# A change to a kernel

A Trainium2 kernel in Tile for eight cores. Each change is traced through the code before it is run; then its result is given, and at the end why.

## The inputs

From the reference program:

~~~python
D_MODEL = 1024
BATCH = 1
SEQ = 256
DEPTH = 2
CHUNK = 64
N_A = DEPTH // 2
N_B = DEPTH - N_A
D_FF = 2816
GMLP_WIDTH = 4 * D_MODEL
GMLP_HALF = GMLP_WIDTH // 2
GMLP_WINDOW = 128
GMLP_GROUPS = 8
GMLP_GROUP_DIM = GMLP_HALF // GMLP_GROUPS
N_HEADS = 16
HEAD_DIM = D_MODEL // N_HEADS
LEFT_CHUNKS = 8
BAND = (LEFT_CHUNKS + 1) * CHUNK
LEFT_PAD = LEFT_CHUNKS * CHUNK
MAX_REL = 4 * CHUNK
N_REL = (CHUNK - 1) + MAX_REL + 1
ALPHA = (2.0 * DEPTH) ** 0.25
BETA = (8.0 * DEPTH) ** -0.25
LN_EPS = 1e-5
N_MOD = 9
kernel_name = "hybrid_gmlp_yoco_chunk_attention_encoder"
_drawn_inputs = setup_float32
def setup_float32(seed: int = 0) -> dict:
    key = jax.random.key(0)
    ks = jax.random.split(key, 24)
    D = D_MODEL
    f32 = jnp.float32
    nrm = lambda k, shape: jax.random.normal(k, shape, dtype=f32)
    v_scale = jnp.concatenate([jnp.ones((D,), f32), jnp.full((D,), BETA, f32)])
    return {
        "x": nrm(ks[0], (BATCH, SEQ, D)),
        "c": nrm(ks[1], (BATCH, D)),
        "w_ada": nrm(ks[2], (DEPTH, D, N_MOD * D)) * (0.1 * D ** -0.5),
        "b_ada": nrm(ks[3], (DEPTH, N_MOD * D)) * 0.01,
        "ln_g": 1.0 + 0.01 * nrm(ks[4], (DEPTH, 3, D)),
        "ln_b": 0.01 * nrm(ks[5], (DEPTH, 3, D)),
        "ffn_gu": nrm(ks[6], (DEPTH, 2, D, 2 * D_FF)) * D ** -0.5,
        "ffn_down": nrm(ks[7], (DEPTH, 2, D_FF, D)) * (BETA * D_FF ** -0.5),
        "gmlp_w_in": nrm(ks[8], (N_A, D, GMLP_WIDTH)) * D ** -0.5,
        "gmlp_b_in": 0.01 * nrm(ks[9], (N_A, GMLP_WIDTH)),
        "gmlp_ln_g": 1.0 + 0.01 * nrm(ks[10], (N_A, GMLP_HALF)),
        "gmlp_ln_b": 0.01 * nrm(ks[11], (N_A, GMLP_HALF)),
        "gmlp_w_s": nrm(ks[12], (N_A, GMLP_GROUPS, GMLP_WINDOW, GMLP_WINDOW)) * (0.5 * GMLP_WINDOW ** -0.5),
        "gmlp_b_s": 1.0 + 0.01 * nrm(ks[13], (N_A, GMLP_GROUPS, GMLP_WINDOW)),
        "gmlp_w_out": nrm(ks[14], (N_A, GMLP_HALF, D)) * (BETA * GMLP_HALF ** -0.5),
        "w_ada_kv": nrm(ks[15], (D, 2 * D)) * (0.1 * D ** -0.5),
        "b_ada_kv": 0.01 * nrm(ks[16], (2 * D,)),
        "w_kv": nrm(ks[17], (D, 2 * D)) * D ** -0.5 * v_scale[None, :],
        "attn_w_q": nrm(ks[18], (N_B, D, D)) * D ** -0.5,
        "attn_rel_bias": 0.5 * nrm(ks[19], (N_B, N_HEADS, N_REL)),
        "attn_w_o": nrm(ks[20], (N_B, D, D)) * (BETA * D ** -0.5),
    }
def setup_float32(seed=0):
    import zlib
    import numpy as np
    out = dict(_drawn_inputs(seed))
    spreads = {}
    factors = {'b_ada': 8.0,
     'gmlp_b_in': 8.0,
     'gmlp_ln_g': 64.0,
     'gmlp_ln_b': 64.0,
     'gmlp_b_s': 54.774,
     'w_ada_kv': 5.077,
     'b_ada_kv': 27.216,
     'attn_rel_bias': 4.599}
    for name, (base, spread) in spreads.items():
        noise = np.random.default_rng([zlib.crc32(name.encode()), seed]).standard_normal(out[name].shape)
        drawn = base * np.exp(spread * noise) if base else spread * noise
        out[name] = __import__('jax').numpy.asarray(drawn.astype(out[name].dtype))
    for name, factor in factors.items():
        out[name] = (out[name] * factor).astype(out[name].dtype)
    return out
def setup_inputs():
    return {k: jnp.asarray(v).astype(jnp.bfloat16) for k, v in setup_float32(0).items()}
~~~

## The kernel

This version passes the check below. Parts that the changes do not touch are left out, as marked.

~~~python
import concourse.bass as bass
from concourse import mybir
F32 = mybir.dt.float32
F32R = mybir.dt.float32r
BF16 = mybir.dt.bfloat16
ALU = mybir.AluOpType
ACT = mybir.ActivationFunctionType
AX = mybir.AxisListType
C8 = ("core_a", "core_b", "hbm")
ALPHA = (2.0 * 2) ** 0.25
EPS = 1e-5
CS = (0, 128, 224)
FF = 352
ORDER = """
mod0 A:rstd,mm0,mm1,rbc,e0,e1,mm2 vec mA A:f0,f1,e2 sx0 A:f2 w4 vec2 own0 w2 rA1 g0 pa0 pb0 A:d01,d2,evac tx1 w5 mod1 sx1
B:rstd,mm0,mm1,rbc,e0,e1,mm2 late rA2 own1 B:f0,f1 A:res,sum B:e2,f2 A:zs B:d01,d2 A:z B:evac A:q lg:5 pg A:rstd,gv pg2
B:res,sum,zs mB gelu B:z,q A:gvst,gu B:rstd rB1 g1 A:gu2,gvar pa1 fo1.0 B:gv,gvst,gu lg:8 pb1 A:gvn B:gu2 A:gus fo1.1 rB2 B:gvar
A:gd,evac g2 B:gvn A:res,sum B:gus A:zs,z,q pa2 B:gd,evac,res A:rstd,mm0 lg:13 A:mm1,rbc silu B:sum A:e0,e1,mm2,f0 fo2.0 pb2 fo2.1
B:zs A:f1,e2 fo2.2 A:f2,d01 mC B:z,q A:d2,evac B:rstd rC1 rC2 B:mm0 A:res B:mm1,rbc A:sum B:e0 A:zs B:e1,mm2 g3 A:z,q B:f0,f1,e2
A:rstd,mm0 lg:18 B:f2,d01,d2 pa3 fo3.0 pb3 A:mm1 B:evac A:rbc B:res A:e0,e1,mm2 fo3.1 fo3.2 B:sum A:f0,f1 B:zs,z,q A:e2,f2,d01
B:rstd,mm0,mm1,rbc,e0,e1,mm2 pkv A:d2 B:f0 A:evac mD B:f1,e2,f2 kv0 kv1 rD1 rD2 B:d01,d2 A:res,sum B:evac,res g4 A:zs,z,q B:sum
exp B:zs A:rstd B:z,q A:aq lg:14 A:rbc B:rstd,aq A:aqf B:rbc pa4 fo4.0 pb4 A:as0 B:aqf A:as1,at0 B:as0,as1 A:at1,ao B:at0,at1
A:aoT B:ao A:ad,evac B:aoT,ad A:res B:evac,res A:sum g5 A:zs,z,q B:sum,zs A:rstd,mm0 lg:1 B:z,q pa5 B:rstd A:mm1 silu2 A:rbc B:mm0
A:e0,e1 B:mm1,rbc fo5.0 pb5 fo5.1 fo5.2 A:mm2,f0 B:e0,e1,mm2 A:f1,e2 B:f0,f1 A:f2 B:e2,f2 A:d01,d2,evac,res B:d01,d2,evac,res
A:sum,zs,z,q B:sum,zs,z,q A:rstd B:rstd A:out B:out
"""
def input_shard_spec():
    return {
        "ffn_down": (None, None, C8, None),
        "gmlp_ln_g": (None, C8),
        "gmlp_ln_b": (None, C8),
        "gmlp_w_s": (None, C8, None, None),
        "gmlp_b_s": (None, C8, None),
        "gmlp_w_out": (None, C8, None),
        "attn_w_q": (None, None, C8),
        "attn_rel_bias": (None, C8, None),
        "attn_w_o": (None, C8, None),
    }
def kernel(tc, ins, outs):
    nc = tc.nc
    out = outs[0]
    G = [list(range(8))]
    with tc.sbuf_pool(name="sb", bufs=1) as sb, tc.sbuf_pool(name="wk", bufs=1) as wk, tc.psum_pool(
        name="pa", bufs=5
    ) as pa, tc.psum_pool(name="pb", bufs=1) as pb:
        cnt = [0]
        def T(shape, dt, name="t"):
            cnt[0] += 1
            return sb.tile(shape, dt, name=f"{name}_{cnt[0]}")
        def R(shape, dt, slot):
            return sb.tile(shape, dt, name="slot_" + slot)
        def K(shape, dt, name, h="x"):
            return wk.tile(shape, dt, name=f"k_{name}_{h}")
        def P():
            return pa.tile([128, 512], F32, name="mm")
        def PS(h="x", shape=(128, 512), dt=F32):
            return pb.tile(list(shape), dt, name=f"st_{h}")
        queue, depth, holding = [], [4], [False]
        held, gate = [], []
        def dma(out, in_):
# ... lines 61 to 64 left out
            if gate:
                tc.add_manual_dep(
# ... lines 67 to 71 left out
            if len(queue) >= depth[0]:
                tc.add_manual_dep(
# ... lines 74 to 84 left out
        def small(out, in_):
            later.append((out, in_))
        def held_small(out, in_):
            held.append(lambda: nc.sync.dma_start(out=out, in_=in_))
        def rows(dst, r, ap, n):
            small(dst[r : r + n, :], ap.rearrange("(q p) -> q p", p=128))
        ones = T([128, 128], F32, "ones")
        nc.gpsimd.memset(ones[:], 1.0)
        identf = T([128, 128], F32, "identf")
        nc.gpsimd.affine_select(out=identf[:], in_=ones[:], pattern=[[-1, 128]], compare_op=ALU.is_equal, fill=0.0,
                                base=0, channel_multiplier=1)
        ident = T([128, 128], BF16, "ident")
        nc.vector.tensor_copy(ident[:], identf[:])
        identm = T([128, 128], BF16, "identm")
        nc.vector.tensor_scalar(identm[:], identf[:], -1.0 / 1024, None, ALU.mult)
        anti = T([128, 128], BF16, "anti")
# ... lines 101 to 105 left out
        on16 = T([128, 128], BF16, "on16")
        nc.vector.memset(on16[:], 1.0)
        mean16 = T([128, 1], BF16, "mean16")
# ... lines 109 to 112 left out
        RBT = {}
# ... lines 114 to 120 left out
        def table(func):
            nc.scalar.activation(dummy[:], nhalf[:], func)
        r1 = T([128, 128], BF16, "r1")
        r2 = T([128, 128], BF16, "r2")
        r3 = T([128, 128], BF16, "r3")
        xt = T([128, 2, 1024], BF16, "xt")
        def vec(eng, dst, r, ap, n):
            eng.dma_start(out=dst[r : r + n, :], in_=ap.rearrange("(q p) -> q p", p=128))
# ... lines 129 to 145 left out
        def load_gu(l, i):
            wg = R([128, 8, 2, FF], BF16, "gu00" if l + i == 2 else f"gu{l}{i}")
            src = ins["ffn_gu"][l, i].rearrange("(k p) n -> p k n", p=128)
            for k in range(0, 8, 2):
                for t in range(2):
                    dma(wg[:, k : k + 2, t, :], src[:, k : k + 2, bass.ds(pid * FF + t * 2816, FF)])
            return wg
        def load_dn(l, i):
            wd = R([128, 3, 1024], BF16, "dn00" if l + i == 2 else f"dn{l}{i}")
            dsrc = ins["ffn_down"][l, i]
            if l + i == 2:
                for q in range(2):
                    dma(wd[0:32, 2, q * 512 : (q + 1) * 512], zeros[0][0:32])
            else:
                nc.vector.memset(wd[0:32, 2, :], 0.0)
            for c in range(2):
                dma(wd[:, c, :], dsrc[c * 128 : c * 128 + 128])
            dma(wd[32:128, 2, :], dsrc[256:352])
            return wd
        WG, WD = {}, {}
# ... lines 166 to 173 left out
        w_in = T([128, 8, 2, 256], BF16, "win")
# ... lines 175 to 180 left out
        ws = T([128, 128], BF16, "ws")
# ... lines 182 to 204 left out
        w_kv = T([128, 8, 2, 128], BF16, "wkv")
# ... lines 206 to 209 left out
        w_q = T([128, 8, 128], BF16, "wq")
        for k in range(0, 8, 4):
            dma(w_q[:, k : k + 4], ins["attn_w_q"][0].rearrange("(k p) n -> p k n", p=128)[:, k : k + 4])
        rb = T([128, 2, 256], BF16, "rb")
# ... lines 214 to 220 left out
        WO = []
        def load_o():
            WO.append(R([128, 1, 1024], BF16, "ada0"))
            dma(WO[0][:, 0, :], ins["attn_w_o"][0])
# ... lines 225 to 227 left out
        def X(name, shape, dt):
            plan[name] = T(shape, dt, "rx")
# ... lines 230 to 248 left out
        ET = mybir.EngineType
        order = tc.manual_schedule(engines={ET.PE, ET.Activation, ET.DVE, ET.Pool, ET.SP})
        with tc.collective(replica_groups=G, shared_outs=[plan[n][:] for n in names], sems=len(names)) as cc, order:
            sem = dict(zip(names, cc.sems))
            def bcast(name, src):
                dst = plan[name]
                d = dst[:, :, 0 : src.shape[-1]]
                cc.remote_dma_broadcast_einops(d, src, remote_sem=sem[name], repeat="R p f -> S p R f")
                cc.wait_inc(sem[name], 16, acquire=[d])
                return dst
            def bias_column(name, key):
                nc.gpsimd.tensor_copy(plan[name][:, :, 128:129], B[key][:].unsqueeze(2))
            def a2a(name, src):
                dst = plan[name]
                cc.remote_dma_broadcast_einops(dst[:], src, remote_sem=sem[name], rearrange="R P S F -> S P R F")
                cc.wait_inc(sem[name], 16, acquire=[dst[:]])
                return dst
            pr = PS("x", (128, 128), BF16)
            nc.tensor.transpose(pr[:, 0:80], r1[0:80, :], ident[0:80, 0:80])
            ca = T([128, 8], BF16, "ca")
            nc.scalar.activation(ca[:], pr[:, 0:8], ACT.Silu)
            c1 = T([128, 72], F32, "c1")
            nc.vector.tensor_copy(c1[:], pr[:, 8:80])
# ... lines 272 to 274 left out
            def sum_x(h):
                nc.scalar.activation(junk[:], xt[:, h, :], ACT.Copy, scale=ALPHA / 8, accum_out=sx[:, h : h + 1])
# ... lines 277 to 279 left out
            def warm(n):
                scratch = PS() if n else None
                for _ in range(n):
                    nc.tensor.matmul(scratch[:], lhsT=ident[:], rhs=wsrc[:], start=True, stop=True)
            def filler():
                scratch = P()
                nc.tensor.matmul(scratch[:], lhsT=ident[:], rhs=wsrc[:], start=True, stop=True)
            def modmm(ps, o0, w, nq, q0=0):
                for q in range(nq):
                    for k in range(8):
                        nc.tensor.matmul(ps[:, o0 + q : o0 + q + 1], lhsT=w[:, k, (q0 + q) * 128 : (q0 + q + 1) * 128], rhs=ca[:, k : k + 1],
                                         start=k == 0, stop=k == 7)
            psx = []
            def transpose_x(h):
                ps = [pa.tile([128, 4, 128], BF16, name="mm") for _ in range(2)]
                for k in range(8):
                    nc.tensor.transpose(ps[k // 4][:, k % 4, :], xt[:, h, k * 128 : (k + 1) * 128], ident[:])
                psx.append(ps)
            xo = T([128, 2, 128], BF16, "xo")
            transpose_x(0)
            ps = PS()
# ... lines 301 to 310 left out
            def modulate(h):
                for k in range(4):
                    nc.vector.tensor_scalar(h0[h][:, k, :], psx[h][0][:, k, :], M0[:, 8 + k : 9 + k], M0[:, k : k + 1], ALU.mult, ALU.add)
                    c = 4 + k
                    nc.scalar.activation(h0[h][:, c, :], psx[h][1][:, k, :], ACT.Identity, scale=M0[:, 8 + c : 9 + c], bias=M0[:, c : c + 1])
            def own_x(h):
                nc.vector.tensor_copy(xo[:, h], xt[:, h, bass.ds(pidv * 128, 128)])
                p = PS()
                nc.tensor.matmul(p[:, 0:128], lhsT=xo[:, h, :], rhs=ident[:], start=True, stop=True)
                nc.scalar.activation(ax[h][:], p[:, 0:128], ACT.Copy, scale=ALPHA)
            MOD = T([128, 18, 8], F32, "MOD")
            cv = T([128, 128], F32, "cv")
            own = T([128, 12], F32, "own")
            ga16 = T([128, 6], BF16, "ga16")
            SB = T([128, 6], F32, "SB")
            lg = cv[:, 0:48].rearrange("p (n c) -> p n c", c=8)
            lb = cv[:, 48:96].rearrange("p (n c) -> p n c", c=8)
            A, B, GB = {}, {}, {}
            def vectors():
                pc = PS("x", (128, 2, 128), BF16)
                nc.tensor.transpose(pc[:, 0, 0:100], r3[0:100, :], ident[0:100, 0:100])
                nc.tensor.transpose(pc[:, 1, 0:104], r2[0:104, :], ident[0:104, 0:104])
                nc.vector.tensor_copy(cv[:, 0:100], pc[:, 0, 0:100])
                nc.vector.tensor_copy(c2[:], pc[:, 1, 0:104])
            def vectors2():
                nc.vector.tensor_copy(own[:], cv[:, 0:96].rearrange("p (m c) -> p m c", c=8)[:, :, bass.ds(pidv, 1)].rearrange("p m o -> p (m o)"))
                a5 = T([128, 1], F32, "A5")
                nc.vector.tensor_copy(a5[:], own[:, 5:6])
                A[5] = a5
                nc.vector.tensor_scalar(ga16[:], own[:, 0:6], ALPHA / 8, None, ALU.mult)
                lbs = T([128, 6], F32, "lbs")
                nc.vector.reduce_sum(lbs[:], lb, axis=AX.X)
                p = PS()
                nc.tensor.matmul(p[:, 0:6], lhsT=ones[:], rhs=lbs[:], start=True, stop=True)
                nc.vector.tensor_scalar(SB[:], p[:, 0:6], ALPHA / 8, None, ALU.mult)
                nc.vector.tensor_scalar(own[:], own[:], ALPHA, None, ALU.mult)
            def mods(group):
                w, q0, nq, cc_, c0, m0_ = {"A": (ada1, 0, 3, c1, 16, 0), "B": (ada1, 3, 4, c1, 40, 3), "C": (ada2, 0, 3, c2, 0, 9),
                                           "D": (ada2, 3, 6, c2, 24, 12)}[group]
                ps = PS()
                modmm(ps, 0, w[:].rearrange("p k q n -> p k (q n)"), nq, q0)
                ntot = nq
                if group == "B":
                    modmm(ps, 4, vkv, 2)
                    ntot = 6
                ms = T([128, ntot], F32, "ms")
                nc.vector.tensor_tensor(ms[:, 0:nq], ps[:, 0:nq], cc_[:, bass.ds(pidv * nq + c0, nq)], ALU.add)
                if group == "B":
                    nc.vector.tensor_tensor(ms[:, 4:6], ps[:, 4:6], c2[:, bass.ds(pidv * 2 + 88, 2)], ALU.add)
                r = bcast("mod" + group, ms[:])
                def rest(first=True, second=True):
                    if first:
                        receive()
                    if second:
                        derive()
                def receive():
                    nc.vector.tensor_copy(MOD[:, m0_ : m0_ + nq, :].rearrange("p m c -> p (m c)").rearrange("p (r q) -> p r q", r=8), r[:, :, 0:nq])
                    if group == "B":
                        nc.vector.tensor_copy(MOD[:, 7:9, :].rearrange("p m c -> p (m c)").rearrange("p (r q) -> p r q", r=8), r[:, :, 4:6])
                def derive():
                    cl = {"A": [(0, 0, 1)], "B": [(1, 1, 4), ("kv", 2, 7)], "C": [(2, 2, 9)], "D": [(3, 3, 12), (4, 4, 15)]}[group]
                    for key, n, j in cl:
                        a = T([128, 1], F32, "A")
                        b = T([128, 8], F32, "B")
                        b16 = T([128, 8], BF16, "B16")
                        nc.vector.scalar_tensor_tensor(a[:], MOD[:, j + 1, bass.ds(pidv, 1)], 1.0, lg[:, n, bass.ds(pidv, 1)], ALU.add, ALU.mult)
                        nc.vector.scalar_tensor_tensor(b[:], MOD[:, j + 1, :], 1.0, lb[:, n, :], ALU.add, ALU.mult)
                        nc.vector.tensor_tensor(b16[:], b[:], MOD[:, j, :], ALU.add)
                        A[key], B[key] = a, b16
                return rest
            later_part = {}
            def gates(n, nk, w):
# ... lines 383 to 387 left out
                GB[n] = gb
                pg = PS("x", (128, 8, 128), BF16)
                for k in range(8):
                    nc.tensor.transpose(pg[:, k, :], g16[:, k : k + 1].broadcast_to([128, 128]), ident[:])
                def part(q):
                    nc.scalar.activation(gb[:, q * 512 : (q + 1) * 512], pg[:, q * 4 : q * 4 + 4, :].rearrange("p a b -> p (a b)"), ACT.Copy)
                def fold(c):
                    t = w or WO[0]
                    nc.gpsimd.tensor_tensor(t[:, c, 512:1024], t[:, c, 512:1024], gb[:, 512:1024], ALU.mult)
                later_part[n] = part, fold
            def rstd(n, h, qr):
                v = K([128, 2], F32, "v1", h)
                nc.vector.reduce_sum(v[:], qr[:].rearrange("p r s -> p s r"), axis=AX.X)
                r = K([128, 1], F32, f"r{n % 2}", h)
                nc.gpsimd.tensor_tensor(r[:], v[:, 0:1], nhalf[:], ALU.pow)
                return r, v
            def start_st(n, h, r, v):
                st = K([128, 3], F32, "st3", h)
                nc.scalar.activation(st[:, 2:3], v[:, 1:2], ACT.Identity, scale=r[:], bias=SB[:, n : n + 1])
                return st
            def rstd_bc(n, h, r):
                pr = PS(h)
                nc.tensor.matmul(pr[:, 0:128], lhsT=r[:].bitcast(F32R).broadcast_to([128, 128]), rhs=identf[:].bitcast(F32R), start=True, stop=True)
                rbt = RBT[n % 2, h]
                nc.vector.tensor_copy(rbt[:, 0:128], pr[:, 0:128])
                return rbt
            def residual(n, h, z, rbt):
                xn = K([128, 128], F32, "xn", h)
                nc.vector.scalar_tensor_tensor(xn[:], z[:], own[:, n : n + 1], rbt[:, 0:128], ALU.mult, ALU.mult)
                nc.scalar.activation(ax[h][:], xn[:], ACT.Identity, bias=own[:, 6 + n : 7 + n])
            def down(pd, c, nk, lhs, rhs):
                for q in range(2):
                    nc.tensor.matmul(pd[q][:], lhsT=lhs, rhs=rhs(q), start=c == 0, stop=c == nk - 1)
            def finish(n, h, st, pd, post):
                ys = K([128, 8, 128], BF16, "ys", h)
                gb = GB[n]
                pv = [p[:].rearrange("p (a b) -> p a b", a=4) for p in pd]
                gv = gb[:].rearrange("p (a b) -> p a b", a=8)
                nc.vector.scalar_tensor_tensor(ys[:, 0:4], pv[0], 1.0, gv[:, 0:4], ALU.mult, ALU.mult, accum_out=st[:, 0:1])
                if n == 0:
                    nc.vector.scalar_tensor_tensor(ys[:, 4:8], pv[1], 1.0, gv[:, 4:8], ALU.mult, ALU.mult, accum_out=st[:, 1:2])
                else:
                    nc.scalar.activation(ys[:, 4:8], pv[1], ACT.Copy, accum_out=st[:, 1:2])
                sr = bcast(("s", n, h), st[:])
                yr = a2a(("y", n, h), ys[:])
                yield "evac"
                post()
                if n < 5:
                    bias_column(("z", n, h), n)
                if n == 2:
                    bias_column(("zk", h), "kv")
                yield "res"
                py = PS(h)
                nm = K([128, 1], BF16, "nm", h)
                with nc.allow_low_precision("mean"):
                    nc.vector.reduce_sum(nm[:], sr[:], axis=AX.XY)
                nc.tensor.matmul(py[:, 0:128], lhsT=identf[:].bitcast(F32R), rhs=ax[h][:].bitcast(F32R), start=True, stop=False)
                for r in range(8):
                    nc.tensor.matmul(py[:, 0:128], lhsT=yr[:, r, :], rhs=ident[:], start=False, stop=False)
                nc.tensor.matmul(py[:, 0:128], lhsT=nm[:].broadcast_to([128, 128]), rhs=identm[:], start=False, stop=True)
                yield "sum"
                zs = K([128, 128], BF16, "zs", h)
                nc.vector.tensor_scalar(zs[:], py[:, 0:128], A[n][:], None, ALU.mult)
                zr = bcast(("z", n, h), zs[:])
                yield "zs"
                z = K([128, 128], BF16, "z", h)
                nc.scalar.activation(z[:], py[:, 0:128], ACT.Copy)
                z2 = K([128, 128], BF16, "z2", h)
                nc.scalar.activation(z2[:], py[:, 0:128], ACT.Square)
                if n == 2:
                    zk = K([128, 128], BF16, "zk", h)
                    nc.vector.tensor_scalar(zk[:], py[:, 0:128], A["kv"][:], None, ALU.mult)
                pq = PS(h)
                nc.tensor.matmul(pq[:, 1:2], lhsT=z[:], rhs=ga16[:, n : n + 1], start=True, stop=True)
                nc.tensor.matmul(pq[:, 0:1], lhsT=z2[:], rhs=mean16[:], start=True, stop=True)
                yield "z"
                sq = K([128, 2], F32, "sq", h)
                nc.vector.tensor_tensor(sq[:], pq[:, 0:2], eps2[:], ALU.add)
                qr = bcast(("q", n, h), sq[:])
                if n == 2:
                    at["zk", h] = bcast(("zk", h), zk[:])
                yield "q"
                return z, zr, qr
            def ffn(n, l, i, h, z, zr, qr):
# ... lines 472 to 476 left out
                def mm(c):
                    pg = P()
                    w = 128 if n == 0 else 129
                    for t in range(2):
                        for k in range(8):
                            i = nc.tensor.matmul(pg[:, t * w : (t + 1) * w], lhsT=wg[:, k, t, CS[c] : CS[c] + 128], rhs=zr[:, k, 0:w],
                                             start=k == 0, stop=k == 7)
                    mark(i)
                    return pg
                sg, t2 = {}, {}
                def epi1(c, pg):
                    sg[c] = K([128, 128], F32, f"sg{c}", h)
                    if n == 0:
                        t2[c] = pg[:, 128:256]
                        nc.scalar.activation(sg[c][:], pg[:, 0:128], ACT.Silu)
                    else:
                        t = K([128, 2, 129], F32, f"t2{c}", h)
                        nc.vector.tensor_tensor(t[:], pg[:, 0:258].rearrange("p (a b) -> p a b", a=2),
                                                rbt[:].unsqueeze(1).broadcast_to([128, 2, 129]), ALU.mult)
                        nc.scalar.activation(sg[c][:], t[:, 0, 0:128], ACT.Silu, bias=t[:, 0, 128:129])
                        t2[c] = t
                def epi2(c):
                    if n == 0:
                        nc.vector.tensor_tensor(act[:, c, :], t2[c], sg[c][:], ALU.mult)
                    else:
                        nc.vector.scalar_tensor_tensor(act[:, c, :], t2[c][:, 1, 0:128], t2[c][:, 1, 128:129], sg[c][:], ALU.add, ALU.mult)
                def dn(c):
                    down(pd, c, 3, act[:, c, :], lambda q: wd[:, c, q * 512 : (q + 1) * 512])
# ... lines 505 to 540 left out
            def prep_gmlp():
                pt = PS("x", (128, 128), BF16)
                nc.tensor.transpose(pt[:], ws[:], ident[:])
                wsT = T([128, 128], BF16, "wsT")
                nc.vector.tensor_copy(wsT[:], pt[:])
                nc.vector.memset(wsT[64:128, 0:64], 0.0)
                gm["wsT"] = wsT
                ps = PS()
                nc.tensor.matmul(ps[:, 0:128], lhsT=on16[:], rhs=wsT[:], start=True, stop=True)
                E = T([128, 2, 128], F32, "E")
                for t in range(2):
                    nc.vector.scalar_tensor_tensor(E[:, t, :], ps[:, 0:128], cv[:, 98 + t : 99 + t], bsb[:], ALU.mult, ALU.add)
                gm["E"] = E
            def prep_gmlp2():
                Bb = B[0]
                pv = PS()
                for k in range(8):
                    nc.tensor.matmul(pv[:, 0:256], lhsT=Bb[:, k : k + 1].broadcast_to([128, 128]), rhs=w_in[:, k, 1, :], start=k == 0, stop=k == 7)
                bv = T([128, 256], F32, "bv")
                nc.vector.tensor_tensor(bv[:], pv[:, 0:256], binv[:], ALU.add)
                gm["bv"] = bv
            def gmlp(h, z, zr, qr):
                rr, v1 = rstd(0, h, qr)
                yield "rstd"
                pv = P()
                for k in range(8):
                    nc.tensor.matmul(pv[:, 0:256], lhsT=zr[:, k, 0:128], rhs=w_in[:, k, 1, :], start=k == 0, stop=k == 7)
                yield "gv"
                vb = K([128, 256], F32, "vb", h)
                nc.vector.scalar_tensor_tensor(vb[:], pv[:, 0:256], rr[:], gm["bv"][:], ALU.mult, ALU.add)
# ... lines 571 to 579 left out
                for t in range(2):
                    for k in range(8):
                        i = nc.tensor.matmul(pu[:, t * 129 : (t + 1) * 129], lhsT=w_in[:, k, 0, t * 128 : (t + 1) * 128], rhs=zr[:, k, 0:129],
                                         start=k == 0, stop=k == 7)
                mark(i)
                yield "gu"
                nc.vector.tensor_tensor(u[:], pu[:, 0:258].rearrange("p (a b) -> p a b", a=2), rbt[:].unsqueeze(1).broadcast_to([128, 2, 129]), ALU.mult)
                bu = K([128, 2], F32, "bu", h)
                nc.vector.tensor_tensor(bu[:], u[:, :, 128], c2[:, bass.ds(pidv * 2 + 72, 2)], ALU.add)
# ... lines 589 to 605 left out
                us = K([128, 2, 128], BF16, "us", h)
                pss = P()
                for t in range(2):
                    i = nc.tensor.matmul(pss[:, t * 128 : (t + 1) * 128], lhsT=vn[:, t * 128 : (t + 1) * 128], rhs=gm["wsT"][:], start=True, stop=True)
                mark(i)
                yield "gvn"
                s1 = K([128, 2, 128], F32, "s1", h)
                for t in range(2):
# ... lines 614 to 625 left out
            def prep_kv():
                Bb = B["kv"]
                ps = PS()
                for k in range(8):
                    nc.tensor.matmul(ps[:, 0:1], lhsT=w_kv[:, k, 1, :], rhs=Bb[:, k : k + 1], start=k == 0, stop=k == 7)
                bv = T([128, 1], F32, "bvv")
                nc.vector.tensor_copy(bv[:], ps[:, 0:1])
                at["bv"] = bv
            def kv(h):
                zr, rr, rbt = at["zk", h], at["r", h], at["rbt", h]
                pk = P()
                for k in range(8):
                    nc.tensor.matmul(pk[:, 0:129], lhsT=w_kv[:, k, 0, :], rhs=zr[:, k, 0:129], start=k == 0, stop=k == 7)
                for k in range(8):
                    nc.tensor.matmul(pk[:, 256:384], lhsT=zr[:, k, 0:128], rhs=w_kv[:, k, 1, :], start=k == 0, stop=k == 7)
                kk = K([128, 129], F32, "kk", h)
                nc.vector.tensor_tensor(kk[:], pk[:, 0:129], rbt[:], ALU.mult)
                nc.scalar.activation(kT[h][:], kk[:, 0:128], ACT.Identity, bias=kk[:, 128:129])
                nc.vector.tensor_scalar(vt[h][:], pk[:, 256:384], rr[:], None, ALU.mult)
            def attn(h, z, zr, qr):
                r, v = rstd(3, h, qr)
                yield "rstd"
                pq = P()
                for k in range(8):
                    i = nc.tensor.matmul(pq[:, 0:129], lhsT=w_q[:, k, :], rhs=zr[:, k, 0:129], start=k == 0, stop=k == 7)
                mark(i)
                yield "aq"
                rbt = rstd_bc(3, h, r)
                yield "rbc"
# ... lines 655 to 662 left out
                for e in range(2):
                    p = P()
                    es = slice(e * 64, e * 64 + 64)
                    for b in range(nb):
                        o = p[:, b * 128 : (b + 1) * 128]
                        d = h - b
                        nc.tensor.matmul(o, lhsT=rb[:, e, d * 128 : (d + 1) * 128], rhs=anti[:], start=True, stop=False)
                        nc.tensor.matmul(o, lhsT=q[es, :], rhs=kT[b][es, :], start=False, stop=True)
                    mx = K([128, 1], F32, f"mx{e}", h)
                    nc.vector.reduce_max(mx[:], p[:, 0 : nb * 128], axis=AX.X, negate=True)
                    pr = K([128, 256], BF16, f"p{e}", h)
                    sme = K([128, 1], F32, f"sm{e}", h)
# ... lines 675 to 679 left out
                for e in range(2):
                    t = K([128, 2, 128], BF16, f"pT{e}", h)
                    pp = pa.tile([128, nb, 128], BF16, name="mm")
                    for b in range(nb):
                        nc.tensor.transpose(pp[:, b, :], pe[e][:, b * 128 : (b + 1) * 128], ident[:])
                    nc.vector.tensor_copy(t[:, 0:nb, :], pp[:])
                    nc.vector.reciprocal(sm[e][:], sm[e][:])
                    pT.append(t)
                    yield f"at{e}"
                po = PS(h)
                for e in range(2):
                    es = slice(e * 64, e * 64 + 64)
                    for b in range(nb):
                        nc.tensor.matmul(po[:, es], lhsT=pT[e][:, b, :], rhs=vt[b][:, es], start=b == 0, stop=b == nb - 1)
                o = K([128, 128], BF16, "o", h)
                for e in range(2):
                    es = slice(e * 64, e * 64 + 64)
                    nc.vector.tensor_scalar(o[:, es], po[:, es], sm[e][:], None, ALU.mult)
                yield "ao"
                pt = PS(h, (128, 128), BF16)
                nc.tensor.transpose(pt[:], o[:], ident[:])
                oT = K([128, 128], BF16, "oT", h)
                nc.vector.tensor_scalar(oT[:], pt[:], at["bv"][:], None, ALU.add)
                yield "aoT"
                pd = [P(), P()]
# ... lines 705 to 707 left out
            def final(h, z, zr, qr):
                r, v = rstd(5, h, qr)
                yield "rstd"
                pf = [pa.tile([128, 4, 128], BF16, name="mm") for _ in range(2)]
                for k in range(8):
                    nc.tensor.transpose(pf[k // 4][:, k % 4, :], zr[:, k, 0:128], ident[:])
                o = K([128, 1024], BF16, "out", h)
                pv = [p[:].rearrange("p a b -> p (a b)") for p in pf]
                nc.vector.scalar_tensor_tensor(o[:, 0:512], pv[0], r[:], bb[:, 0:512], ALU.mult, ALU.add)
                nc.sync.dma_start(out=out[0, h * 128 : (h + 1) * 128, 0:512], in_=o[:, 0:512])
# ... lines 718 to 722 left out
            def stream(h):
                s = yield from ffn(0, 0, 0, h, None, h0[h], None)
                s = yield from gmlp(h, *s)
                s = yield from ffn(2, 0, 1, h, *s)
                s = yield from ffn(3, 1, 0, h, *s)
                s = yield from attn(h, *s)
                s = yield from ffn(5, 1, 1, h, *s)
                yield from final(h, *s)
            def load(n):
                holding[0], depth[0] = False, 99
                for _ in range(n):
                    held.pop(0)()
                holding[0] = True
            def mark(ins):
                at["pe"] = ins
            S = [stream(0), stream(1)]
            rest = {}
            def m(g):
                rest[g] = mods(g)
# ... lines 742 to 782 left out
            for token in ORDER.split():
                head, _, until = token.partition(":")
                if head in ("ld", "lg"):
                    if head == "lg":
                        gate.append(at["pe"])
# ... lines 788 to 803 left out
~~~

## The check

Each version is built for the chip and then run in the instruction-level simulator with its race detector on. The run must end, and the outputs must be finite and agree with the reference within bounds. A version can fail by a data race, a semaphore race, a deadlock, NaN or inf, wrong values, a read of memory that it has not written, or a refusal by the build. The simulator fills memory that was never written with NaN and refuses most reads of bytes that still belong to an earlier tile. Tile gives a tile its slot at its first write; tiles of one tag take their slots in the order in which the code first writes them, while other ready work may be reordered; a deadlock over slots is found when the kernel is built.

## Change 1, to the kernel above

~~~diff
--- before.py
+++ after.py
@@ -13,16 +13,17 @@
 FF = 352
 ORDER = """
 mod0 A:rstd,mm0,mm1,rbc,e0,e1,mm2 vec mA A:f0,f1,e2 sx0 A:f2 w4 vec2 own0 w2 rA1 g0 pa0 pb0 A:d01,d2,evac tx1 w5 mod1 sx1
-B:rstd,mm0,mm1,rbc,e0,e1,mm2 late rA2 own1 B:f0,f1 A:res,sum B:e2,f2 A:zs B:d01,d2 A:z B:evac A:q lg:5 pg A:rstd,gv pg2
-B:res,sum,zs mB gelu B:z,q A:gvst,gu B:rstd rB1 g1 A:gu2,gvar pa1 fo1.0 B:gv,gvst,gu lg:8 pb1 A:gvn B:gu2 A:gus fo1.1 rB2 B:gvar
-A:gd,evac g2 B:gvn A:res,sum B:gus A:zs,z,q pa2 B:gd,evac,res A:rstd,mm0 lg:13 A:mm1,rbc silu B:sum A:e0,e1,mm2,f0 fo2.0 pb2 fo2.1
-B:zs A:f1,e2 fo2.2 A:f2,d01 mC B:z,q A:d2,evac B:rstd rC1 rC2 B:mm0 A:res B:mm1,rbc A:sum B:e0 A:zs B:e1,mm2 g3 A:z,q B:f0,f1,e2
-A:rstd,mm0 lg:18 B:f2,d01,d2 pa3 fo3.0 pb3 A:mm1 B:evac A:rbc B:res A:e0,e1,mm2 fo3.1 fo3.2 B:sum A:f0,f1 B:zs,z,q A:e2,f2,d01
-B:rstd,mm0,mm1,rbc,e0,e1,mm2 pkv A:d2 B:f0 A:evac mD B:f1,e2,f2 kv0 kv1 rD1 rD2 B:d01,d2 A:res,sum B:evac,res g4 A:zs,z,q B:sum
-exp B:zs A:rstd B:z,q A:aq lg:14 A:rbc B:rstd,aq A:aqf B:rbc pa4 fo4.0 pb4 A:as0 B:aqf A:as1,at0 B:as0,as1 A:at1,ao B:at0,at1
-A:aoT B:ao A:ad,evac B:aoT,ad A:res B:evac,res A:sum g5 A:zs,z,q B:sum,zs A:rstd,mm0 lg:1 B:z,q pa5 B:rstd A:mm1 silu2 A:rbc B:mm0
-A:e0,e1 B:mm1,rbc fo5.0 pb5 fo5.1 fo5.2 A:mm2,f0 B:e0,e1,mm2 A:f1,e2 B:f0,f1 A:f2 B:e2,f2 A:d01,d2,evac,res B:d01,d2,evac,res
-A:sum,zs,z,q B:sum,zs,z,q A:rstd B:rstd A:out B:out
+B:rstd,mm0,mm1,rbc,e0,e1,mm2 late rA2 own1 B:f0,f1 A:res,sum B:e2,f2 A:zs B:d01,d2 A:z B:evac A:q gelu pg B:res lg:2 lg:2 lg:2
+A:rstd,gv B:sum,zs pg2 B:z,q lg:2 A:gvst,gu B:rstd lg:2 lg:1 A:gu2,gvar B:gv mB B:gvst,gu,gu2 lg:2 lg:2 rB1 g1 A:gvn B:gvar lg:2
+lg:2 lg:2 pa1 fo1.0 pb1 fo1.1 rB2 g2 pa2 fo2.0 B:gvn A:gus B:gus pb2 fo2.1 lg:2 A:gd,evac B:gd,evac A:res,sum fo2.2 B:res,sum lg:2
+A:zs,z,q,rstd B:zs mC B:z,q,rstd lg:1 lg:2 lg:2 silu lg:2 rC1 lg:2 lg:2 A:mm0,mm1,rbc,e0 rC2 A:e1,mm2,f0,f1,e2
+B:mm0,mm1,rbc,e0,e1,mm2,f0 A:f2,d01,d2 B:f1,e2 A:evac B:f2,d01 A:res B:d2 g3 A:sum B:evac,res A:zs,z,q B:sum,zs A:rstd,mm0 B:z,q
+lg:2 lg:6 A:mm1 pa3 lg:1 lg:2 fo3.0 A:rbc B:rstd,mm0,mm1 A:e0 B:rbc pb3 fo3.1 fo3.2 B:e0,e1,mm2 A:e1,mm2 lg:2 B:f0,f1 pkv
+B:e2,f2,d01 A:f0,f1 mD A:e2,f2 lg:2 lg:2 exp kv0 B:d2,evac kv1 rD1 rD2 A:d01,d2 B:res,sum A:evac,res B:zs,z,q A:sum B:rstd A:zs
+B:aq A:z,q B:rbc g4 B:aqf A:rstd B:as0,as1 A:aq,rbc pa4 A:aqf B:at0,at1 fo4.0 A:as0,as1 lg:3 B:ao lg:2 A:at0 B:aoT A:at1,ao B:ad
+pb4 B:evac A:aoT,ad B:res A:evac,res B:sum g5 B:zs,z,q silu2 A:sum,zs pa5 B:rstd,mm0 A:z,q B:mm1 A:rstd B:rbc,e0,e1 A:mm0,mm1 lg:1
+A:rbc fo5.0 pb5 B:mm2,f0 A:e0,e1,mm2 B:f1,e2 fo5.1 fo5.2 A:f0,f1 B:f2,d01,d2 A:e2,f2,d01,d2 B:evac,res A:evac,res B:sum,zs,z,q
+A:sum,zs,z,q B:rstd A:rstd B:out A:out
 """
 def input_shard_spec():
     return {
@@ -250,6 +251,9 @@
         order = tc.manual_schedule(engines={ET.PE, ET.Activation, ET.DVE, ET.Pool, ET.SP})
         with tc.collective(replica_groups=G, shared_outs=[plan[n][:] for n in names], sems=len(names)) as cc, order:
             sem = dict(zip(names, cc.sems))
+            last = [None]
+            def PE(op, *args, **kw):
+                last[0] = getattr(nc.tensor, op)(*args, **kw)
             def bcast(name, src):
                 dst = plan[name]
                 d = dst[:, :, 0 : src.shape[-1]]
@@ -264,7 +268,7 @@
                 cc.wait_inc(sem[name], 16, acquire=[dst[:]])
                 return dst
             pr = PS("x", (128, 128), BF16)
-            nc.tensor.transpose(pr[:, 0:80], r1[0:80, :], ident[0:80, 0:80])
+            PE("transpose", pr[:, 0:80], r1[0:80, :], ident[0:80, 0:80])
             ca = T([128, 8], BF16, "ca")
             nc.scalar.activation(ca[:], pr[:, 0:8], ACT.Silu)
             c1 = T([128, 72], F32, "c1")
@@ -280,20 +284,20 @@
             def warm(n):
                 scratch = PS() if n else None
                 for _ in range(n):
-                    nc.tensor.matmul(scratch[:], lhsT=ident[:], rhs=wsrc[:], start=True, stop=True)
+                    PE("matmul", scratch[:], lhsT=ident[:], rhs=wsrc[:], start=True, stop=True)
             def filler():
                 scratch = P()
-                nc.tensor.matmul(scratch[:], lhsT=ident[:], rhs=wsrc[:], start=True, stop=True)
+                PE("matmul", scratch[:], lhsT=ident[:], rhs=wsrc[:], start=True, stop=True)
             def modmm(ps, o0, w, nq, q0=0):
                 for q in range(nq):
                     for k in range(8):
-                        nc.tensor.matmul(ps[:, o0 + q : o0 + q + 1], lhsT=w[:, k, (q0 + q) * 128 : (q0 + q + 1) * 128], rhs=ca[:, k : k + 1],
+                        PE("matmul", ps[:, o0 + q : o0 + q + 1], lhsT=w[:, k, (q0 + q) * 128 : (q0 + q + 1) * 128], rhs=ca[:, k : k + 1],
                                          start=k == 0, stop=k == 7)
             psx = []
             def transpose_x(h):
                 ps = [pa.tile([128, 4, 128], BF16, name="mm") for _ in range(2)]
                 for k in range(8):
-                    nc.tensor.transpose(ps[k // 4][:, k % 4, :], xt[:, h, k * 128 : (k + 1) * 128], ident[:])
+                    PE("transpose", ps[k // 4][:, k % 4, :], xt[:, h, k * 128 : (k + 1) * 128], ident[:])
                 psx.append(ps)
             xo = T([128, 2, 128], BF16, "xo")
             transpose_x(0)
@@ -316,7 +320,7 @@
             def own_x(h):
                 nc.vector.tensor_copy(xo[:, h], xt[:, h, bass.ds(pidv * 128, 128)])
                 p = PS()
-                nc.tensor.matmul(p[:, 0:128], lhsT=xo[:, h, :], rhs=ident[:], start=True, stop=True)
+                PE("matmul", p[:, 0:128], lhsT=xo[:, h, :], rhs=ident[:], start=True, stop=True)
                 nc.scalar.activation(ax[h][:], p[:, 0:128], ACT.Copy, scale=ALPHA)
             MOD = T([128, 18, 8], F32, "MOD")
             cv = T([128, 128], F32, "cv")
@@ -328,8 +332,8 @@
             A, B, GB = {}, {}, {}
             def vectors():
                 pc = PS("x", (128, 2, 128), BF16)
-                nc.tensor.transpose(pc[:, 0, 0:100], r3[0:100, :], ident[0:100, 0:100])
-                nc.tensor.transpose(pc[:, 1, 0:104], r2[0:104, :], ident[0:104, 0:104])
+                PE("transpose", pc[:, 0, 0:100], r3[0:100, :], ident[0:100, 0:100])
+                PE("transpose", pc[:, 1, 0:104], r2[0:104, :], ident[0:104, 0:104])
                 nc.vector.tensor_copy(cv[:, 0:100], pc[:, 0, 0:100])
                 nc.vector.tensor_copy(c2[:], pc[:, 1, 0:104])
             def vectors2():
@@ -341,7 +345,7 @@
                 lbs = T([128, 6], F32, "lbs")
                 nc.vector.reduce_sum(lbs[:], lb, axis=AX.X)
                 p = PS()
-                nc.tensor.matmul(p[:, 0:6], lhsT=ones[:], rhs=lbs[:], start=True, stop=True)
+                PE("matmul", p[:, 0:6], lhsT=ones[:], rhs=lbs[:], start=True, stop=True)
                 nc.vector.tensor_scalar(SB[:], p[:, 0:6], ALPHA / 8, None, ALU.mult)
                 nc.vector.tensor_scalar(own[:], own[:], ALPHA, None, ALU.mult)
             def mods(group):
@@ -388,7 +392,7 @@
                 GB[n] = gb
                 pg = PS("x", (128, 8, 128), BF16)
                 for k in range(8):
-                    nc.tensor.transpose(pg[:, k, :], g16[:, k : k + 1].broadcast_to([128, 128]), ident[:])
+                    PE("transpose", pg[:, k, :], g16[:, k : k + 1].broadcast_to([128, 128]), ident[:])
                 def part(q):
                     nc.scalar.activation(gb[:, q * 512 : (q + 1) * 512], pg[:, q * 4 : q * 4 + 4, :].rearrange("p a b -> p (a b)"), ACT.Copy)
                 def fold(c):
@@ -407,7 +411,7 @@
                 return st
             def rstd_bc(n, h, r):
                 pr = PS(h)
-                nc.tensor.matmul(pr[:, 0:128], lhsT=r[:].bitcast(F32R).broadcast_to([128, 128]), rhs=identf[:].bitcast(F32R), start=True, stop=True)
+                PE("matmul", pr[:, 0:128], lhsT=r[:].bitcast(F32R).broadcast_to([128, 128]), rhs=identf[:].bitcast(F32R), start=True, stop=True)
                 rbt = RBT[n % 2, h]
                 nc.vector.tensor_copy(rbt[:, 0:128], pr[:, 0:128])
                 return rbt
@@ -417,7 +421,7 @@
                 nc.scalar.activation(ax[h][:], xn[:], ACT.Identity, bias=own[:, 6 + n : 7 + n])
             def down(pd, c, nk, lhs, rhs):
                 for q in range(2):
-                    nc.tensor.matmul(pd[q][:], lhsT=lhs, rhs=rhs(q), start=c == 0, stop=c == nk - 1)
+                    PE("matmul", pd[q][:], lhsT=lhs, rhs=rhs(q), start=c == 0, stop=c == nk - 1)
             def finish(n, h, st, pd, post):
                 ys = K([128, 8, 128], BF16, "ys", h)
                 gb = GB[n]
@@ -441,10 +445,10 @@
                 nm = K([128, 1], BF16, "nm", h)
                 with nc.allow_low_precision("mean"):
                     nc.vector.reduce_sum(nm[:], sr[:], axis=AX.XY)
-                nc.tensor.matmul(py[:, 0:128], lhsT=identf[:].bitcast(F32R), rhs=ax[h][:].bitcast(F32R), start=True, stop=False)
+                PE("matmul", py[:, 0:128], lhsT=identf[:].bitcast(F32R), rhs=ax[h][:].bitcast(F32R), start=True, stop=False)
                 for r in range(8):
-                    nc.tensor.matmul(py[:, 0:128], lhsT=yr[:, r, :], rhs=ident[:], start=False, stop=False)
-                nc.tensor.matmul(py[:, 0:128], lhsT=nm[:].broadcast_to([128, 128]), rhs=identm[:], start=False, stop=True)
+                    PE("matmul", py[:, 0:128], lhsT=yr[:, r, :], rhs=ident[:], start=False, stop=False)
+                PE("matmul", py[:, 0:128], lhsT=nm[:].broadcast_to([128, 128]), rhs=identm[:], start=False, stop=True)
                 yield "sum"
                 zs = K([128, 128], BF16, "zs", h)
                 nc.vector.tensor_scalar(zs[:], py[:, 0:128], A[n][:], None, ALU.mult)
@@ -458,8 +462,8 @@
                     zk = K([128, 128], BF16, "zk", h)
                     nc.vector.tensor_scalar(zk[:], py[:, 0:128], A["kv"][:], None, ALU.mult)
                 pq = PS(h)
-                nc.tensor.matmul(pq[:, 1:2], lhsT=z[:], rhs=ga16[:, n : n + 1], start=True, stop=True)
-                nc.tensor.matmul(pq[:, 0:1], lhsT=z2[:], rhs=mean16[:], start=True, stop=True)
+                PE("matmul", pq[:, 1:2], lhsT=z[:], rhs=ga16[:, n : n + 1], start=True, stop=True)
+                PE("matmul", pq[:, 0:1], lhsT=z2[:], rhs=mean16[:], start=True, stop=True)
                 yield "z"
                 sq = K([128, 2], F32, "sq", h)
                 nc.vector.tensor_tensor(sq[:], pq[:, 0:2], eps2[:], ALU.add)
@@ -479,10 +483,9 @@
                     w = 128 if n == 0 else 129
                     for t in range(2):
                         for k in range(8):
-                            i = nc.tensor.matmul(pg[:, t * w : (t + 1) * w], lhsT=wg[:, k, t, CS[c] : CS[c] + 128], rhs=zr[:, k, 0:w],
+                            PE("matmul", pg[:, t * w : (t + 1) * w], lhsT=wg[:, k, t, CS[c] : CS[c] + 128], rhs=zr[:, k, 0:w],
                                              start=k == 0, stop=k == 7)
-                    mark(i)
-                    return pg
+                        return pg
                 sg, t2 = {}, {}
                 def epi1(c, pg):
                     sg[c] = K([128, 128], F32, f"sg{c}", h)
@@ -540,13 +543,13 @@
             gm = {}
             def prep_gmlp():
                 pt = PS("x", (128, 128), BF16)
-                nc.tensor.transpose(pt[:], ws[:], ident[:])
+                PE("transpose", pt[:], ws[:], ident[:])
                 wsT = T([128, 128], BF16, "wsT")
                 nc.vector.tensor_copy(wsT[:], pt[:])
                 nc.vector.memset(wsT[64:128, 0:64], 0.0)
                 gm["wsT"] = wsT
                 ps = PS()
-                nc.tensor.matmul(ps[:, 0:128], lhsT=on16[:], rhs=wsT[:], start=True, stop=True)
+                PE("matmul", ps[:, 0:128], lhsT=on16[:], rhs=wsT[:], start=True, stop=True)
                 E = T([128, 2, 128], F32, "E")
                 for t in range(2):
                     nc.vector.scalar_tensor_tensor(E[:, t, :], ps[:, 0:128], cv[:, 98 + t : 99 + t], bsb[:], ALU.mult, ALU.add)
@@ -555,7 +558,7 @@
                 Bb = B[0]
                 pv = PS()
                 for k in range(8):
-                    nc.tensor.matmul(pv[:, 0:256], lhsT=Bb[:, k : k + 1].broadcast_to([128, 128]), rhs=w_in[:, k, 1, :], start=k == 0, stop=k == 7)
+                    PE("matmul", pv[:, 0:256], lhsT=Bb[:, k : k + 1].broadcast_to([128, 128]), rhs=w_in[:, k, 1, :], start=k == 0, stop=k == 7)
                 bv = T([128, 256], F32, "bv")
                 nc.vector.tensor_tensor(bv[:], pv[:, 0:256], binv[:], ALU.add)
                 gm["bv"] = bv
@@ -564,7 +567,7 @@
                 yield "rstd"
                 pv = P()
                 for k in range(8):
-                    nc.tensor.matmul(pv[:, 0:256], lhsT=zr[:, k, 0:128], rhs=w_in[:, k, 1, :], start=k == 0, stop=k == 7)
+                    PE("matmul", pv[:, 0:256], lhsT=zr[:, k, 0:128], rhs=w_in[:, k, 1, :], start=k == 0, stop=k == 7)
                 yield "gv"
                 vb = K([128, 256], F32, "vb", h)
                 nc.vector.scalar_tensor_tensor(vb[:], pv[:, 0:256], rr[:], gm["bv"][:], ALU.mult, ALU.add)
@@ -579,9 +582,8 @@
                 pu = P()
                 for t in range(2):
                     for k in range(8):
-                        i = nc.tensor.matmul(pu[:, t * 129 : (t + 1) * 129], lhsT=w_in[:, k, 0, t * 128 : (t + 1) * 128], rhs=zr[:, k, 0:129],
+                        PE("matmul", pu[:, t * 129 : (t + 1) * 129], lhsT=w_in[:, k, 0, t * 128 : (t + 1) * 128], rhs=zr[:, k, 0:129],
                                          start=k == 0, stop=k == 7)
-                mark(i)
                 yield "gu"
                 nc.vector.tensor_tensor(u[:], pu[:, 0:258].rearrange("p (a b) -> p a b", a=2), rbt[:].unsqueeze(1).broadcast_to([128, 2, 129]), ALU.mult)
                 bu = K([128, 2], F32, "bu", h)
@@ -606,8 +608,7 @@
                 us = K([128, 2, 128], BF16, "us", h)
                 pss = P()
                 for t in range(2):
-                    i = nc.tensor.matmul(pss[:, t * 128 : (t + 1) * 128], lhsT=vn[:, t * 128 : (t + 1) * 128], rhs=gm["wsT"][:], start=True, stop=True)
-                mark(i)
+                    PE("matmul", pss[:, t * 128 : (t + 1) * 128], lhsT=vn[:, t * 128 : (t + 1) * 128], rhs=gm["wsT"][:], start=True, stop=True)
                 yield "gvn"
                 s1 = K([128, 2, 128], F32, "s1", h)
                 for t in range(2):
@@ -627,7 +628,7 @@
                 Bb = B["kv"]
                 ps = PS()
                 for k in range(8):
-                    nc.tensor.matmul(ps[:, 0:1], lhsT=w_kv[:, k, 1, :], rhs=Bb[:, k : k + 1], start=k == 0, stop=k == 7)
+                    PE("matmul", ps[:, 0:1], lhsT=w_kv[:, k, 1, :], rhs=Bb[:, k : k + 1], start=k == 0, stop=k == 7)
                 bv = T([128, 1], F32, "bvv")
                 nc.vector.tensor_copy(bv[:], ps[:, 0:1])
                 at["bv"] = bv
@@ -635,9 +636,9 @@
                 zr, rr, rbt = at["zk", h], at["r", h], at["rbt", h]
                 pk = P()
                 for k in range(8):
-                    nc.tensor.matmul(pk[:, 0:129], lhsT=w_kv[:, k, 0, :], rhs=zr[:, k, 0:129], start=k == 0, stop=k == 7)
+                    PE("matmul", pk[:, 0:129], lhsT=w_kv[:, k, 0, :], rhs=zr[:, k, 0:129], start=k == 0, stop=k == 7)
                 for k in range(8):
-                    nc.tensor.matmul(pk[:, 256:384], lhsT=zr[:, k, 0:128], rhs=w_kv[:, k, 1, :], start=k == 0, stop=k == 7)
+                    PE("matmul", pk[:, 256:384], lhsT=zr[:, k, 0:128], rhs=w_kv[:, k, 1, :], start=k == 0, stop=k == 7)
                 kk = K([128, 129], F32, "kk", h)
                 nc.vector.tensor_tensor(kk[:], pk[:, 0:129], rbt[:], ALU.mult)
                 nc.scalar.activation(kT[h][:], kk[:, 0:128], ACT.Identity, bias=kk[:, 128:129])
@@ -647,8 +648,7 @@
                 yield "rstd"
                 pq = P()
                 for k in range(8):
-                    i = nc.tensor.matmul(pq[:, 0:129], lhsT=w_q[:, k, :], rhs=zr[:, k, 0:129], start=k == 0, stop=k == 7)
-                mark(i)
+                    PE("matmul", pq[:, 0:129], lhsT=w_q[:, k, :], rhs=zr[:, k, 0:129], start=k == 0, stop=k == 7)
                 yield "aq"
                 rbt = rstd_bc(3, h, r)
                 yield "rbc"
@@ -666,8 +666,8 @@
                     for b in range(nb):
                         o = p[:, b * 128 : (b + 1) * 128]
                         d = h - b
-                        nc.tensor.matmul(o, lhsT=rb[:, e, d * 128 : (d + 1) * 128], rhs=anti[:], start=True, stop=False)
-                        nc.tensor.matmul(o, lhsT=q[es, :], rhs=kT[b][es, :], start=False, stop=True)
+                        PE("matmul", o, lhsT=rb[:, e, d * 128 : (d + 1) * 128], rhs=anti[:], start=True, stop=False)
+                        PE("matmul", o, lhsT=q[es, :], rhs=kT[b][es, :], start=False, stop=True)
                     mx = K([128, 1], F32, f"mx{e}", h)
                     nc.vector.reduce_max(mx[:], p[:, 0 : nb * 128], axis=AX.X, negate=True)
                     pr = K([128, 256], BF16, f"p{e}", h)
@@ -681,7 +681,7 @@
                     t = K([128, 2, 128], BF16, f"pT{e}", h)
                     pp = pa.tile([128, nb, 128], BF16, name="mm")
                     for b in range(nb):
-                        nc.tensor.transpose(pp[:, b, :], pe[e][:, b * 128 : (b + 1) * 128], ident[:])
+                        PE("transpose", pp[:, b, :], pe[e][:, b * 128 : (b + 1) * 128], ident[:])
                     nc.vector.tensor_copy(t[:, 0:nb, :], pp[:])
                     nc.vector.reciprocal(sm[e][:], sm[e][:])
                     pT.append(t)
@@ -690,14 +690,14 @@
                 for e in range(2):
                     es = slice(e * 64, e * 64 + 64)
                     for b in range(nb):
-                        nc.tensor.matmul(po[:, es], lhsT=pT[e][:, b, :], rhs=vt[b][:, es], start=b == 0, stop=b == nb - 1)
+                        PE("matmul", po[:, es], lhsT=pT[e][:, b, :], rhs=vt[b][:, es], start=b == 0, stop=b == nb - 1)
                 o = K([128, 128], BF16, "o", h)
                 for e in range(2):
                     es = slice(e * 64, e * 64 + 64)
                     nc.vector.tensor_scalar(o[:, es], po[:, es], sm[e][:], None, ALU.mult)
                 yield "ao"
                 pt = PS(h, (128, 128), BF16)
-                nc.tensor.transpose(pt[:], o[:], ident[:])
+                PE("transpose", pt[:], o[:], ident[:])
                 oT = K([128, 128], BF16, "oT", h)
                 nc.vector.tensor_scalar(oT[:], pt[:], at["bv"][:], None, ALU.add)
                 yield "aoT"
@@ -710,7 +710,7 @@
                 yield "rstd"
                 pf = [pa.tile([128, 4, 128], BF16, name="mm") for _ in range(2)]
                 for k in range(8):
-                    nc.tensor.transpose(pf[k // 4][:, k % 4, :], zr[:, k, 0:128], ident[:])
+                    PE("transpose", pf[k // 4][:, k % 4, :], zr[:, k, 0:128], ident[:])
                 o = K([128, 1024], BF16, "out", h)
                 pv = [p[:].rearrange("p a b -> p (a b)") for p in pf]
                 nc.vector.scalar_tensor_tensor(o[:, 0:512], pv[0], r[:], bb[:, 0:512], ALU.mult, ALU.add)
@@ -733,8 +733,6 @@
                 for _ in range(n):
                     held.pop(0)()
                 holding[0] = True
-            def mark(ins):
-                at["pe"] = ins
             S = [stream(0), stream(1)]
             rest = {}
             def m(g):
@@ -784,7 +782,7 @@
                 head, _, until = token.partition(":")
                 if head in ("ld", "lg"):
                     if head == "lg":
-                        gate.append(at["pe"])
+                        gate.append(last[0])
                     load(int(until))
                     continue
                 if head in ("A", "B"):
~~~

### Trace

1. The hunks, in order.
- ORDER: the token string is rewritten from the second line. It moves stream steps A/B, the table tokens `gelu silu exp silu2`, the gate tokens `g1..g5`, `pa`/`pb`/`fo`, the modulation tokens and the `lg:` loads.
- `last = [None]` and `def PE(op, *args, **kw)`: a Python wrapper that stores the newest TensorE instruction.
- Many hunks replace `nc.tensor.matmul(` and `nc.tensor.transpose(` by `PE("matmul", ` and `PE("transpose", ` with operands unchanged. They cover set-up, `warm`, `filler`, `modmm`, `transpose_x`, `own_x`, `vectors`, `vectors2`, `gates`, `rstd_bc`, `down`, `finish`, `prep_gmlp`, `prep_gmlp2`, `gmlp`, `prep_kv`, `kv`, `attn` and `final`.
- `ffn`'s `mm(c)`: `mark(i)` goes, and the `return pg` line is rewritten. It touches a `pa` tile of tag "mm".
- `gmlp` and `attn`: `mark(i)` goes.
- `def mark` goes, and `gate.append(at["pe"])` becomes `gate.append(last[0])`.

2. ORDER, loads. `load(n)` runs `held.pop(0)()` n times, so the sum of all `lg:` counts must not exceed the number held. Old: 5+8+13+18+14+1 = 59. New, by string line: first changed line 2+2+2 = 6; second 2+2+1+2+2+2 = 11, giving 17; third 2+2+2+2 = 8, giving 25; fourth 1+2+2+2+2+2 = 11, giving 36; fifth 0; sixth 2+6+1+2+2 = 13, giving 49; seventh 2+2 = 4, giving 53; eighth 3+2 = 5, giving 58; ninth 1, giving 59. The totals agree, so no pop comes from an empty list.

3. ORDER, generator steps. For `gmlp` the yields include "rstd", "gv", "gu", "gvn", then `finish`'s "evac", "res", "sum", "zs", "z", "q". New stream A after the first FFN reads `rstd,gv`, `gvst,gu`, `gu2,gvar`, `gvn`, `gus`, `gd,evac`, `res,sum`, `zs,z,q`. Stream B reads `rstd`, `gv`, `gvst,gu,gu2`, `gvar`, `gvn`, `gus`, `gd,evac`, `res,sum`, `zs`, `z,q`. Each stream keeps its old internal order; only the interleaving between the two differs.

4. ORDER, values needed before use. Does any reader of `B`, `A`, `GB` or `gm` run before its producer?
- `pg2` reads `B[0]`; `rA2` precedes it on the same line group.
- `A:gvst` and later use `gm["bv"]`; the vb line follows the "gv" yield, and `pg2` stands between `A:rstd,gv` and `A:gvst`.
- `finish` at n = 1 reads `GB[1]`; `g1` comes before `A:gd,evac`.
- `bias_column(("z", 1, h), 1)` reads `B[1]`, and `A["kv"]`/`B["kv"]` come from group "B"; `rB2` stands before both `gd,evac` tokens.
- Group "C" serves n = 2. `mC` and `rC1`, `rC2` all precede `A:evac` of that layer, and `g2` comes earlier still.
- `kv0 kv1` follow `pkv`, which follows `rB2`; both precede `A:as0` and `B:as0`.
These all hold in the printed text. Which function some tokens call is in a left-out part (lines 742 to 803), so nothing more is claimed about them.

5. The `PE` wrapper. Is the name or its value a problem? `ET.PE` is an attribute of the enum, not the local name, so `manual_schedule(engines={ET.PE, ...})` is unaffected and in any case precedes the definition. `getattr(nc.tensor, op)(*args, **kw)` calls the same builder with the same operands. `last[0]` is a list cell, so no `nonlocal` is needed. The wrapper returns None, but every printed use of the old return value `i` is removed along with `mark(i)`.

6. The gate. The first `lg:2` comes after `B:res`. By then `PE("transpose", pr[:, 0:80], ...)` at the start of the collective block and many later calls have set `last[0]`, so `gate.append(last[0])` appends an instruction and not None. The instruction was issued earlier in program order than the load it gates, so this edge alone points backward. How `dma` uses the gate is partly left out.

7. The `mm(c)` hunk of `ffn`. The new body reads:
`for t in range(2):` / `for k in range(8):` / `PE("matmul", pg[:, t * w : (t + 1) * w], ...)` / `return pg`.
The question is which block `return pg` belongs to. `for t in range(2):` stands at 20 spaces. The removed `mark(i)` and the removed `return pg` stand at 20. The added `return pg` stands at 24, the column of `for k in range(8):`. It is therefore the last statement of the `t` loop's body.
By hand for n = 0, c = 0, w = 128:
- t = 0: k = 0 to 7 writes `pg[:, 0:128]`, with start at k = 0 and stop at k = 7. Then `return pg` leaves the function.
- t = 1: never runs, so `pg[:, 128:256]` gets no matmul.
For n = 2, 3 and 5, w = 129: columns 0:129 are written and 129:258 are not. The same holds for c = 1 and c = 2. The call is valid Python, and the caller still gets a tile.

8. Who reads the missing half? In `epi1` for n == 0, `t2[c] = pg[:, 128:256]` only takes a view, and `nc.scalar.activation(sg[c][:], pg[:, 0:128], ACT.Silu)` reads the written half. In `epi2`, `nc.vector.tensor_tensor(act[:, c, :], t2[c], sg[c][:], ALU.mult)` reads `pg[:, 128:256]`, which is bytes 512 to 1023 of the bank on every partition. Could some other line fill them? `pg = P()` is private to the call, and no other printed line writes through it. The matmul at t = 0 names only `[:, 0:128]`. Per the Trainium skill's PSUM page, `first_mm` clears written-bits of the bank and leaves unwritten data as it was, so start=True at t = 0 does not supply zeros.

9. What lies there? Tag "mm" has 5 slots. Before the first `A:mm0`, `transpose_x(0)` takes two of them with `[128, 4, 128]` BF16 tiles of 1024 bytes. The remaining slots were untouched by any printed line, and `warm` uses `PS()`, which is the `pb` pool. In an untouched slot, bytes 512 to 1023 were never written. In a slot that held an x transpose, those bytes belong to the earlier tile. Both are reads of bytes the new tile never wrote. The first such read is step `A:f0` of the first FFN, on the first changed-free line of ORDER, so no altered token comes into it.

10. Later layers. For n = 2, `nc.vector.tensor_tensor(t[:], pg[:, 0:258]...` reads columns 129:258 unwritten by the same fault, but it is reached later. The u projection in `gmlp` is intact: its `t` loop runs twice, because there only `mark(i)` was dropped. `pss` and `pq` in `gmlp` and `attn` are complete too.

11. Could something stop the kernel earlier, at build? The wrapper operands are unchanged. The slot demand on "mm" per `mm(c)` is still one tile, with its first write still present. Whether the new interleaving strains the five slots cannot be settled fully, since parts of `ffn`, `gmlp`, `attn` and the token loop are left out; nothing printed shows a cycle.

12. Weighing. The early `return pg` is certain on every schedule and core: the up-projection half of every FFN tile is never computed, and it is read as early as `A:f0`. The forecast is a read of PSUM bytes that the tile never wrote. If the simulator let the fill through instead, NaN would spread from `act` through the down matmul, so E is the second choice. The load counts and token moves rank far behind.

Verdict before the run: it reads memory that it has not written, or goes out of bounds (chance of passing: 2 in 100).

### Result

The version read memory that it had not written, or went out of bounds.

~~~text
concourse.bass_interp.WorkerFailure: Worker process crashed during simulation: 1 (exit code 1), 2 (exit code 1), 3 (exit code 1), 4 (exit code 1), 5 (exit code 1), 6 (exit code 1), 7 (exit code 1), 8 (exit code 1)
Worker 1 raised RuntimeError: Attempt to read data for psum tensor mm_325 (id: 6) accessed memory that's uninitialized
(The other workers' errors are in this exception's `raised`, and on stderr.)
~~~

## Trying a fix

Step 7 of the trace found this fault: `return pg` stands inside the `for t in range(2):` loop. The psum tensor mm_325 of the message fits a `P()` tile named "mm" whose second half no matmul wrote, likely the first that `epi2` read, as step 8 tells.

~~~diff
--- before.py
+++ after.py
@@ -486,5 +486,5 @@
                             PE("matmul", pg[:, t * w : (t + 1) * w], lhsT=wg[:, k, t, CS[c] : CS[c] + 128], rhs=zr[:, k, 0:w],
                                              start=k == 0, stop=k == 7)
-                        return pg
+                    return pg
                 sg, t2 = {}, {}
                 def epi1(c, pg):
~~~

With `return pg` at the column of `for t in range(2):`, both halves of each tile are written before `epi1` and `epi2` read them. No tile, slot or semaphore is added. What remains is the new ORDER, which the first fault hid: a table or load moved past its reader. The load total of 59 and the step order hold, so passing is likelier. Chance of passing: 84 in 100.

The patched version was refused by the build.

~~~text
[INTERNAL_ERROR] [NCC_INLA001] Unhandled exception with message: === BIR verification failed ===
Reason: Instruction output is consumed by FP32r matmult I-573 but is not rounded to FP32r
Instruction: I-440
Opcode: Activation
Instruction Source: (Activation: I-440)Source Kernel "test_kernel:timed_kernel"File "kernel.py",line 324
~~~

### A second try, on top of the first

The first fault is no longer reported; another shows, this time from the build. I-440 is the Activation at line 324 of the patched file, counted from the hunk headers: the `ACT.Copy` in `own_x` that writes `ax[h][:]`, to all appearance as plain float32. I-573, an FP32r matmult, reads it; the printed reader is the first matmul of `finish`'s "sum" step, through `ax[h][:].bitcast(F32R)`. The bitcast renames the bytes and rounds nothing. The change only wrapped that matmul in `PE`; the kernel above has the same pair and passed, and the message does not show why this build differs. A repair can round every producer or read plain float32. The reader is the better place, since `residual` writes `ax` as well. `rstd_bc` bitcasts an unrounded `r` in the same way and is mended too.

~~~diff
--- before.py
+++ after.py
@@ -412,5 +412,5 @@
             def rstd_bc(n, h, r):
                 pr = PS(h)
-                PE("matmul", pr[:, 0:128], lhsT=r[:].bitcast(F32R).broadcast_to([128, 128]), rhs=identf[:].bitcast(F32R), start=True, stop=True)
+                PE("matmul", pr[:, 0:128], lhsT=r[:].broadcast_to([128, 128]), rhs=identf[:], start=True, stop=True)
                 rbt = RBT[n % 2, h]
                 nc.vector.tensor_copy(rbt[:, 0:128], pr[:, 0:128])
@@ -446,5 +446,5 @@
                 with nc.allow_low_precision("mean"):
                     nc.vector.reduce_sum(nm[:], sr[:], axis=AX.XY)
-                PE("matmul", py[:, 0:128], lhsT=identf[:].bitcast(F32R), rhs=ax[h][:].bitcast(F32R), start=True, stop=False)
+                PE("matmul", py[:, 0:128], lhsT=identf[:], rhs=ax[h][:], start=True, stop=False)
                 for r in range(8):
                     PE("matmul", py[:, 0:128], lhsT=yr[:, r, :], rhs=ident[:], start=False, stop=False)
~~~

Both printed FP32r matmuls become plain float32, a form that `vectors2` already uses with `ones` and `lbs`, so the rounding rule no longer applies to them and values can only gain precision. Tiles, slots and semaphores stay as they were. The risks are an FP32r matmul in a left-out line, a float32 matmul opening a group that bf16 ones continue, and a fault in the new ORDER that the refusal hid. Chance of passing: 66 in 100.

The patched version passed the check.

The patch cures the first fault: both halves are written. The pass, not on a chip, confirms that the build accepts plain float32 reads. It gives up FP32r in the "sum" step and `rstd_bc`. No run tested the `rstd_bc` hunk alone. Rounding in `own_x` and `residual` was another place, for `ax` alone. That `ax` is plain float32 rests on a left-out line. Why the kernel above passed with the same pair stays open.

## Why change 1 failed

The rule that decides the case is the checker's, from the message and the stated check: most reads of bytes that the tile has not written are refused. Before the change, `return pg` stood after the `t` loop, so both halves were computed. The ORDER rewrite plays no part in this fault.

The build has a second rule, as its message puts it: an Activation's output that an FP32r matmult consumes must be rounded to FP32r by the Activation that wrote it. A `bitcast(F32R)` on the reader does not round. The kernel above has the same lines and passed, and nothing shown says what protected them there.

A chip would be harmed by the first fault (not run): the PSUM page says unwritten bytes keep old data, so every FFN would multiply by leftovers and give wrong numbers with no error.

The trace in hindsight. The forecast was right, by the true cause. Step 7 decided it, by reading the column of `return pg` and running `t = 0` and `t = 1`; step 8 found the reader.

The load sum of 59 in step 2 recounts to 59. One claim is not fully settled by the print: step 9 says that the remaining slots "were untouched by any printed line" and names only `warm`. The printed `filler()` also takes a `P()` tile and writes all 512 columns of it, and where it is called, if at all, is left out. The forecast does not rest on this, because bytes that an earlier tile wrote are still unwritten by the new one.

Step 11's doubt about the slots closes with the first result: the version with the new ORDER was built and reached the simulator. Its question whether something could stop the kernel at build looked at slots and operands. It did not ask about the FP32r rounding rule, which refused the version with only `return pg` mended.

To carry over. When a mechanical rewrite deletes a line beside a `return` in nested loops, compare the column of the re-added `return` with each `for` and run the outer loop's second trip by hand; then find who reads the part that trip should have written.
